# A change to a kernel

A Trainium2 kernel in Tile. Each change is traced through the code before it is run; then its result is given, and at the end why.

## The inputs

From the reference program:

~~~python
D_MODEL = 2048
BATCH = 1
SEQ = 512
DEPTH = 2
N_MIXERS = 2
N_RET_LAYERS = (DEPTH + 1) // 2
N_MLA_LAYERS = DEPTH // 2
EPS = 1e-6
ROPE_BASE = 10000.0
BLOCK = 128
RET_HEADS = 8
RET_DK = D_MODEL // RET_HEADS
RET_DV = 2 * RET_DK
RET_WIDTH = RET_HEADS * RET_DV
RET_QK = RET_HEADS * RET_DK
RET_IN = 2 * RET_QK + 2 * RET_WIDTH
MLA_HEADS = 16
MLA_NOPE = 128
MLA_ROPE = 64
MLA_V = 128
MLA_Q_RANK = 512
MLA_KV_RANK = 512
MLA_WIDTH = MLA_HEADS * MLA_V
MLA_IN = MLA_Q_RANK + MLA_KV_RANK + MLA_ROPE + MLA_WIDTH
kernel_name = "hybrid_retention_mla_adaln"
_drawn_inputs = setup_inputs
def setup_inputs(seed: int = 0) -> dict:
    key = jax.random.key(seed)
    ks = jax.random.split(key, 18)
    def w(k, shape, fan_in, gain=1.0):
        return jax.random.normal(k, shape, jnp.float32) * (gain * fan_in ** -0.5)
    def gain(k, shape):
        return 1.0 + 0.05 * jax.random.normal(k, shape, jnp.float32)
    x = jax.random.normal(ks[0], (BATCH, SEQ, D_MODEL), jnp.float32)
    c = jax.random.normal(ks[1], (BATCH, D_MODEL), jnp.float32)
    start = jax.random.randint(ks[2], (BATCH, 1), 0, 1024, dtype=jnp.int32)
    positions = start + jnp.arange(SEQ, dtype=jnp.int32)[None, :]
    return {
        "x": x,
        "c": c,
        "positions": positions,
        "ada_w": w(ks[3], (DEPTH, D_MODEL, 3 * D_MODEL), D_MODEL, 0.5),
        "ada_b": 0.01 * jax.random.normal(ks[4], (DEPTH, 3 * D_MODEL), jnp.float32),
        "norm_g": gain(ks[5], (DEPTH, D_MODEL)),
        "ret_w_in": w(ks[6], (N_RET_LAYERS, D_MODEL, RET_IN), D_MODEL),
        "ret_gn_g": gain(ks[7], (N_RET_LAYERS, RET_WIDTH)),
        "ret_w_out": w(ks[8], (N_RET_LAYERS, RET_WIDTH, D_MODEL), RET_WIDTH),
        "mla_w_in": w(ks[9], (N_MLA_LAYERS, D_MODEL, MLA_IN), D_MODEL),
        "mla_q_norm_g": gain(ks[10], (N_MLA_LAYERS, MLA_Q_RANK)),
        "mla_w_uq": w(ks[11], (N_MLA_LAYERS, MLA_Q_RANK, MLA_HEADS * (MLA_NOPE + MLA_ROPE)), MLA_Q_RANK),
        "mla_kv_norm_g": gain(ks[12], (N_MLA_LAYERS, MLA_KV_RANK)),
        "mla_w_ukv": w(ks[13], (N_MLA_LAYERS, MLA_KV_RANK, MLA_HEADS * (MLA_NOPE + MLA_V)), MLA_KV_RANK),
        "mla_w_out": w(ks[14], (N_MLA_LAYERS, MLA_WIDTH, D_MODEL), MLA_WIDTH),
        "final_norm_g": gain(ks[15], (D_MODEL,)),
    }
def setup_inputs(seed=0):
    import zlib
    import numpy as np
    out = dict(_drawn_inputs(seed))
    spreads = {}
    factors = {'ada_b': 5.757,
     'norm_g': 2.897,
     'ret_gn_g': 5.685,
     'mla_q_norm_g': 8.0,
     'mla_kv_norm_g': 8.0}
    for name, (base, spread) in spreads.items():
        noise = np.random.default_rng([zlib.crc32(name.encode()), seed]).standard_normal(out[name].shape)
        drawn = base * np.exp(spread * noise) if base else spread * noise
        out[name] = jnp.asarray(drawn.astype(out[name].dtype))
    for name, factor in factors.items():
        out[name] = (out[name] * factor).astype(out[name].dtype)
    return out
~~~

## The kernel

This version passes the check below. Parts that the changes do not touch are left out, as marked.

~~~python
import math
from contextlib import ExitStack, contextmanager
import concourse.bass as bass
import concourse.tile as tile
from concourse import mybir
from concourse.masks import make_causal_mask, make_identity
from concourse._compat import with_exitstack
F32 = mybir.dt.float32
F32R = mybir.dt.float32r
I32 = mybir.dt.int32
AF = mybir.ActivationFunctionType
ALU = mybir.AluOpType
AX = mybir.AxisListType
P = 128
T = 512
NT = T // P
D = 2048
KD = D // P
# ... lines 19 to 62 left out
):
    nc = tc.nc
    PE, ACT, DVE, POOL = nc.tensor, nc.scalar, nc.vector, nc.gpsimd
    x = x[0]
    w_ret_in, w_ret_out = ret_w_in[0], ret_w_out[0]
    w_mla_in, w_uq, w_ukv, w_mla_out = mla_w_in[0], mla_w_uq[0], mla_w_ukv[0], mla_w_out[0]
    base = ctx.enter_context(tc.tile_pool(name="base", bufs=1))
    psum = ctx.enter_context(tc.tile_pool(name="psum", bufs=4, space=bass.MemoryType.PSUM))
    dram = ctx.enter_context(tc.tile_pool(name="dram", bufs=1, space=bass.MemoryType.DRAM))
# ... lines 72 to 75 left out
    sg2_d = dram.tile([D, T], F32, name="sg2_d")
    o2_d = dram.tile([D, T], F32, name="o2_d")
    c_d = dram.tile([1, D], F32, name="c_d")
    def big(name, dt=F32R):
        return base.tile([P, 2, T], dt, tag="big", bufs=16, name=name)
    def k4(name, dt=F32R):
        return base.tile([P, 2, T], dt, tag="k4", bufs=8, name=name)
    def k4b(name, dt=F32R):
        return base.tile([P, 2, T], dt, tag="k4b", bufs=4, name=name)
    def tmp(name, shape=(P, T)):
        return base.tile(list(shape), F32, tag="tmp", bufs=6, name=name)
    def acc(name):
        return psum.tile([P, T], F32, tag="acc", bufs=4, name=name)
    def aux(name):
        return psum.tile([P, T], F32, tag="aux", bufs=4, name=name)
    def small(name, n=1):
        return base.tile([P, n], F32, tag="small", bufs=24, name=name)
# ... lines 93 to 103 left out
        DVE.tensor_scalar(out=v, in0=src, scalar1=mul, scalar2=EPS, op0=ALU.mult, op1=ALU.add)
        r = small(f"{name}_r", n)
        POOL.tensor_tensor(out=r, in0=v, in1=mhalf[:, :n], op=ALU.pow)
# ... lines 107 to 123 left out
    def rows(w, u, n, c0, cn):
# ... lines 125 to 168 left out
    POOL.dma_start(vcol, vecs)
# ... lines 170 to 172 left out
    qn_c, kvn_c = vcol[:, 128:132], vcol[:, 132:136]
# ... lines 174 to 178 left out
    def modulate(i, ps_shift, ps_scale, k0, n):
        if ps_shift is not None:
            DVE.tensor_add(b_col[i][:, k0 : k0 + n], ps_shift, bias_c[i][:, k0 : k0 + n])
        if ps_scale is not None:
            s = small(f"mod{i}_{k0}", n)
            DVE.tensor_add(s, ps_scale, bias_c[i][:, KD + k0 : KD + k0 + n])
            return DVE.scalar_tensor_tensor(
                out=a_col[i][:, k0 : k0 + n], in0=s, scalar=1.0,
                in1=norm_c[i][:, k0 : k0 + n], op0=ALU.add, op1=ALU.mult,
            )
    def make_h(i, kt, src, dst):
        sc, bi = a_col[i][:, kt : kt + 1], b_col[i][:, kt : kt + 1]
        ACT.activation(dst[:, 0, :], src, AF.Identity, bias=bi, scale=sc)
        hf = tmp(f"h{i}_{kt}f")
# ... lines 193 to 196 left out
    def rotary_tables(cos, sin, col, signed, name, queue):
        pos_i = base.tile([P, T], I32, tag="tmp", bufs=6, name=f"{name}_pi")
        queue.dma_start(pos_i, positions.rearrange("o t -> (o t)").partition_broadcast(P))
        r, k, kh = sin, cos, pos_i.bitcast(F32)
        yield
        DVE.tensor_copy(r, pos_i)
        DVE.tensor_scalar(out=r, in0=r, scalar1=rt[:, col : col + 1], scalar2=None, op0=ALU.mult)
        magic = 1.5 * 2.0**23
        DVE.tensor_scalar(out=k, in0=r, scalar1=1.0 / (2 * math.pi), scalar2=magic, op0=ALU.mult, op1=ALU.add)
        DVE.tensor_scalar(out=k, in0=k, scalar1=-magic, scalar2=None, op0=ALU.add)
        yield
        DVE.tensor_scalar(out=kh, in0=k, scalar1=magic * 2048, scalar2=None, op0=ALU.add)
        DVE.tensor_scalar(out=kh, in0=kh, scalar1=-magic * 2048, scalar2=None, op0=ALU.add)
        DVE.tensor_sub(k, k, kh)
        yield
        rest, step = 2 * math.pi, 2.0**-9
        for _ in range(4):
            part = math.floor(rest / step) * step
            rest -= part
            step *= 2.0**-12
            for q in (kh, k):
                DVE.scalar_tensor_tensor(out=r, in0=q, scalar=-part, in1=r, op0=ALU.mult, op1=ALU.add)
            yield
        lim = 3.1415925
        DVE.tensor_scalar(out=r, in0=r, scalar1=lim, scalar2=-lim, op0=ALU.min, op1=ALU.max)
        DVE.scalar_tensor_tensor(out=k, in0=r, scalar=-1.0, in1=r, op0=ALU.mult, op1=ALU.max)
        yield
        ACT.activation(sin, r, AF.Sin)
        ACT.activation(cos, k, AF.Sin, bias=rt[:, 3:4], scale=-1.0)
        if signed:
            DVE.tensor_scalar(out=sin, in0=sin, scalar1=rt[:, 2:3], scalar2=None, op0=ALU.mult)
        yield
    def head_units(w, n_units, c0, cn, name, kn=2):
        return [
            (
                lambda u=u: load_w([(whole, rows(w, u, kn, c0, cn))], kn, cn, f"{name}_{u}"),
# ... lines 233 to 238 left out
    def qk_parts(h, u):
        return [
            (lambda raw: raw[:, :, 0:256], rows(w_ret_in, u, 2, h * 256, 256)),
            (lambda raw: raw[:, :, 256:512], rows(w_ret_in, u, 2, 2048 + h * 256, 256)),
# ... lines 243 to 245 left out
    NU = KD // 2
# ... lines 247 to 254 left out
    def first_load(kind, u):
        cn = 512
        tags = (("k4b", 4), ("k4b", 4)) if kind == "g" else (("whi", 3), ("wlo", 3))
        raw = big(f"{kind}0_{u}_raw", F32) if u == 0 else base.tile(
            [P, 2, cn], F32, tag="raw", bufs=3, name=f"{kind}0_{u}_raw"
        )
        c0 = {"v": 4096, "g": 8192}.get(kind)
        for dst, src in qk_parts(0, u) if kind == "qk" else [(whole, rows(w_ret_in, u, 2, c0, cn))]:
            nc.sync.dma_start(dst(raw), src)
        def prepare():
            hl = [base.tile([P, 2, cn], F32R, tag=t, bufs=n, name=f"{kind}0_{u}_{t}{i}") for i, (t, n) in enumerate(tags)]
# ... lines 266 to 269 left out
    def load_mod(kt, s):
        aw = l0p.tile([P, D], F32, tag="aw", bufs=4, name=f"aw_{kt}_{s}")
        n = 2 if kt == 0 else 1
        for j in range(n):
            cols = slice(j * D // n, (j + 1) * D // n)
            nc.sync.dma_start(aw[:, cols], ada_t[0, s * D + kt * P : s * D + (kt + 1) * P, cols])
        return aw
    mods = {}
    mod_halves = {}
    def sum_mod(kt, s, half=None):
        aw, n = mods[kt, s], 1 if half is None else 2
# ... lines 281 to 283 left out
        cols = slice(j * D // n, (j + 1) * D // n)
        DVE.scalar_tensor_tensor(
            out=aw[:, cols], in0=aw[:, cols], scalar=1.0, in1=c_all[:, cols], op0=ALU.mult, op1=ALU.mult,
            accum_out=col[:, j : j + 1],
# ... lines 288 to 294 left out
    def make_first(kt):
# ... lines 296 to 302 left out
        dst, src = big(f"hT_{kt}"), xT[kt // 2][:, kt % 2, :]
# ... lines 304 to 306 left out
        hf = tmp(f"h0_{kt}f")
        queued(lambda: ACT.activation(hf, src, AF.Identity, bias=bi, scale=sc))
        return lambda: DVE.tensor_sub(dst[:, 1, :], hf, dst[:, 0, :].bitcast(F32))
    def swap(old, new):
        if old is not None:
            partial[old] = []
            for b, ps in enumerate(banks[old]):
                keep = l0p.tile([P, T], F32, tag="part", bufs=5, name=f"part_{old}_{len(loaded)}_{b}")
# ... lines 315 to 317 left out
        for b, keep in enumerate(partial.pop(new, ())):
            ACT.copy(banks[new][b], keep)
    def products(kind, kt):
        for late in (False, True):
            for b in range(first_sets[kind][0]):
                product(kind, kt, b, late)
    def product(kind, kt, b, late):
        lhs, rhs = first_sets[kind][1](loaded[kind, kt // 2], kt, b)
        passes = [(0, 0), (0, 1), (1, 0)]
        low = passes.pop(2 if kind == "v" else 1)
        for i, j in (low,) if late else passes:
            PE.matmul(
                banks[kind][b], lhs[i], rhs[j], start=kt == 0 and i + j == 0, stop=kt == KD - 1 and late,
                skip_group_check=True,
            )
    def bank_products(kind, u):
        for b in range(first_sets[kind][0]):
            for kt in (2 * u, 2 * u + 1):
                for late in (False, True):
                    product(kind, kt, b, late)
    A_, V_, T_, S_ = (getattr(mybir.EngineType, e) for e in ("Activation", "DVE", "PE", "SP"))
    @contextmanager
    def behind(*engines):
        with ExitStack() as stack:
            for e in engines:
                ins = next((i for i in reversed(nc.cur_bb.bb.instructions) if i.engine == e), None)
                if ins is not None:
                    stack.enter_context(tc.issue_after(ins))
            yield
    def queued(fn, *args):
        with behind(A_, V_, T_, S_):
            return fn(*args)
    H = T // 2
    def sums_tile(n, more):
        shape = [P, 2, 2, H]
        if n < 8:
            return base.tile(shape, F32R, tag="k4", bufs=8, name=f"sums_{n}")
        if n < 12:
            return base.tile(shape, F32R, tag="k4b", bufs=4, name=f"sums_{n}")
        return more(shape, f"sums_{n}")
    def form_sums(u, acts, sums, staged, more, late=False):
        e, o = (tmp(f"h_{2 * u + i}_f") for i in range(2))
        for f, kt in ((e, 2 * u), (o, 2 * u + 1)):
            DVE.tensor_add(f, acts[kt][:, 0, :].bitcast(F32), acts[kt][:, 1, :].bitcast(F32))
        f = staged(f"sums_{u}_f")
        DVE.tensor_add(f[0][:, 0, :], e[:, H:], o[:, H:])
        DVE.tensor_sub(f[0][:, 1, :], f[0][:, 0, :], e[:, :H])
        DVE.tensor_sub(f[1][:, 0, :], e[:, :H], e[:, H:])
        DVE.tensor_sub(f[1][:, 1, :], o[:, :H], f[0][:, 1, :])
        def part():
            for i in range(2):
                s = sums[2 * u + i] = sums_tile(2 * u + i, more)
                split(f[i], s[:, :, 0, :], s[:, :, 1, :])
        if late:
            return part
        part()
    def staged0(name):
        f = base.tile([P, 4, H], F32, tag="k4b", bufs=4, name=name)
        return f[:, 0:2, :], f[:, 2:4, :]
    xs = [[big(f"x_{t}_{j}", F32) for j in range(2)] for t in range(NT)]
    for t in range(NT):
        for j in range(2):
            nc.sync.dma_start(
                xs[t][j], x[t * P : (t + 1) * P, j * 1024 : (j + 1) * 1024].rearrange("p (a b) -> p a b", a=2)
            )
    prepares = {}
    def load_first(kind, u):
# ... lines 385 to 393 left out
    c_all = l0p.tile([P, D], F32, name="c_all")
    queued(ACT.dma_start, c_all[0:1, :], c)
    queued(ACT.dma_start, rt, rot_c)
    queued(ACT.activation, small("silu_first"), ones[:, 0:1], AF.Silu)
    c_ps = [acc(f"c_ps{j}") for j in range(4)]
    for j, ps in enumerate(c_ps):
        queued(PE.matmul, ps, ones[0:1, :], c_all[0:1, j * T : (j + 1) * T], True, True)
    def silu(j):
        ACT.activation(c_all[:, j * T : (j + 1) * T], c_ps[j], AF.Silu)
# ... lines 403 to 405 left out
    def square(t):
        ACT.activation(k4b(f"x_sq_{t}_0", F32), xs[t][0], AF.Square, accum_out=ss[t][:, 0:1])
        DVE.scalar_tensor_tensor(
            out=k4b(f"x_sq_{t}_1", F32), in0=xs[t][1], scalar=1.0, in1=xs[t][1], op0=ALU.mult, op1=ALU.mult,
            accum_out=ss[t][:, 1:2],
# ... lines 411 to 413 left out
        norm[t] = rsqrt(s1, 1, 1.0 / D, f"x_{t}")
    diags = []
    def diagonal(t):
        diags.append(l0p.tile([P, P], F32, tag="diag", bufs=4, name=f"x_diag{t}"))
        DVE.tensor_scalar(out=diags[t], in0=ident, scalar1=norm[t], scalar2=None, op0=ALU.mult)
# ... lines 419 to 431 left out
    for t in range(NT):
        queued(square, t)
        queued(silu, t)
        if t == 0:
            queued(
                lambda: DVE.scalar_tensor_tensor(
                    out=bias1, in0=bias_c[0][:, KD:], scalar=1.0, in1=norm_c[0], op0=ALU.add, op1=ALU.mult
# ... lines 439 to 443 left out
    POOL.dma_start(c_d, c_all[0:1, :])
# ... lines 445 to 452 left out
    factors = tmp("x_factors")
# ... lines 454 to 465 left out
    late = {}
    sums1 = {}
    def prepare_ahead(u, first=None):
# ... lines 469 to 481 left out
        late[u] = queued(prepares[there, u])
        queued(low)
        queued(sum_mod, 2 * u + 1, 1)
    def prepare_behind(u):
        low = queued(make_first, 2 * u + 1)
        queued(late[u])
# ... lines 488 to 491 left out
    for half in range(2):
# ... lines 493 to 520 left out
    late[1] = queued(prepares["v", 1])
# ... lines 522 to 525 left out
    for u in range(1, NU):
        here, there = ("v", "qk") if u % 2 == 0 else ("qk", "v")
        more = u + 1 < NU
# ... lines 529 to 536 left out
        elif more:
# ... lines 538 to 549 left out
        if more:
# ... lines 551 to 553 left out
        else:
            for b, ps in enumerate(banks["qk"]):
                st = tmp(f"qk0_st{b}")
                queued(ACT.copy, st, ps)
                POOL.dma_start(qk_d[b * P : (b + 1) * P, :], st)
# ... lines 559 to 561 left out
            for n, t in enumerate(ret_tables):
                POOL.dma_start(tables_d[n * P : (n + 1) * P, :], t)
            sum_parts = [queued(form_sums, n, hT, sums1, staged0, None, True) for n in range(2)]
            for b, ps in enumerate(banks["g"]):
                st = tmp(f"g0_st{b}")
# ... lines 567 to 573 left out
    def keep_rows(ps, dst_d, r0, name, func=AF.Identity, own=None):
        st = lpp.tile([P, T], F32, tag="st", bufs=2, name=name) if own is None else own(name)
        ACT.activation(st, ps, func)
        POOL.dma_start(dst_d[r0 : r0 + P, :], st)
    def form(acts, sums, n, u, b):
# ... lines 579 to 591 left out
    def plain_steps(nu, kn, parts, cn, name, take, n, lhs, rhs, evac, seeded=False, **kw):
        banks = {}
        def step(u):
# ... lines 595 to 604 left out
            def multiply():
# ... lines 606 to 636 left out
    def seven_steps(h, block, form, raw_tile, part_tiles, finish, rows):
        x_, s_, y_, z_, m1, m4, m5 = ([None] * 2 for _ in range(7))
# ... lines 639 to 648 left out
        def step(second, u):
# ... lines 650 to 685 left out
            def multiply():
# ... lines 687 to 713 left out
    def seven_rows_steps(name, load_half, acts, sums, raw_tile, part_tiles, finish, rows):
        x_, s_, y_, z_, m1, m4, m5 = ([] for _ in range(7))
# ... lines 716 to 737 left out
        def step(second, u):
# ... lines 739 to 774 left out
            def multiply():
# ... lines 776 to 801 left out
    def heads_steps(h):
        wvg = w_ret_in[:, 4096:12288].rearrange("k (j n) -> k j n", j=2)
        def finish(x_, s_, y_, m4, m5):
            for b in range(2):
                keep_rows(x_[b], v_d, h * T + b * P, f"v{h}_st{b}")
            for b in range(2):
                keep_rows(s_[b], g_d, h * T + b * P, f"g{h}_st{b}", AF.Silu, tmp)
            for b in range(2):
                r0 = h * T + (2 + b) * P
                DVE.tensor_add(m4[b], m4[b], y_[b])
                POOL.dma_start(v_d[r0 : r0 + P, :], m4[b])
                DVE.tensor_add(m5[b], m5[b], y_[b])
                ACT.activation(m5[b], m5[b], AF.Silu)
                POOL.dma_start(g_d[r0 : r0 + P, :], m5[b])
# ... lines 816 to 820 left out
    sums2 = {}
# ... lines 822 to 829 left out
        return lpp.tile(shape, F32R, tag="sums", bufs=4, name=name)
# ... lines 831 to 834 left out
    def qk_steps(h):
        def load_half(u, odd_, j):
            c0 = j * 2048 + h * 256
            return w_ret_in[:, c0 : c0 + 256].rearrange("(u i e p) n -> u e p i n", i=2, e=2, p=P)[u, odd_]
        def finish(x, s, y, m4, m5):
            def store(j, half, t):
                r0 = (4 * h + 2 * j) * P
                POOL.dma_start(
                    qk_d[r0 : r0 + 2 * P, half * H : (half + 1) * H].rearrange("(b p) n -> p b n", p=P),
                    t.rearrange("p (b n) -> p b n", b=2),
                )
            for j, ps in enumerate((x, s)):
                st = lpp.tile([P, T], F32, tag="st", bufs=2, name=f"qk{h}_st{j}")
                ACT.copy(st, ps)
                store(j, 0, st)
            for j, m in enumerate((m4, m5)):
                DVE.tensor_add(m, m, y)
                store(j, 1, m)
# ... lines 853 to 856 left out
    for h in range(1, RH):
        if h == 1:
            steps += plain_steps(
# ... lines 860 to 862 left out
                sums=lambda u: {0: 2, 1: 3, 2: 4, 4: 5, 5: 6, 6: 7}.get(u),
# ... lines 864 to 867 left out
    def later_modulation(pieces, silu_c, pool, buffers):
        n = 0
        for i, sect, part in pieces:
            name = f"mod_{i}_{sect}_{part}"
            mc = base.tile([P, 2, 8], F32, tag="mod_c", bufs=2, name=f"{name}_c")
            for b in range(8):
                for j in range(2):
                    tag, bufs = buffers[n % len(buffers)]
                    n += 1
                    aw = pool.tile([P, 2, T], F32, tag=tag, bufs=bufs, name=f"{name}_{b}{j}")
                    r0 = sect * D + (8 * part + b) * P
                    nc.sync.dma_start(
                        aw, ada_t[i, r0 : r0 + P, j * 1024 : (j + 1) * 1024].rearrange("p (a n) -> p a n", a=2)
                    )
                    def add(aw=aw, j=j, b=b, mc=mc, what=(i, sect, part)):
                        DVE.scalar_tensor_tensor(
                            out=aw, in0=aw, scalar=1.0, in1=silu_c[j], op0=ALU.mult, op1=ALU.mult,
                            accum_out=mc[:, j, b : b + 1],
                        )
                        if b == 7 and j == 1:
                            use_modulation(*what, mc)
                    yield add
    def use_modulation(i, sect, part, mc):
        both = small(f"mod_{i}_{sect}_{part}_s", 8)
        DVE.tensor_add(both, mc[:, 0, :], mc[:, 1, :])
        if sect == 2:
            cols = slice(part * 8, part * 8 + 8)
            DVE.tensor_add(gate_c[i][:, cols], both, gate_bias[i][:, cols])
        else:
            modulate(i, both if sect == 0 else None, both if sect == 1 else None, part * 8, 8)
    def load_c(pool, tag, bufs):
        halves_ = [pool.tile([P, 2, T], F32, tag=tag, bufs=bufs, name=f"c_{tag}{j}") for j in range(2)]
        for j, half in enumerate(halves_):
            nc.sync.dma_start(
                half.rearrange("p a n -> p (a n)"),
                c_d[0:1, j * 1024 : (j + 1) * 1024].rearrange("o n -> (o n)").partition_broadcast(P),
            )
        return halves_
# ... lines 906 to 919 left out
    pools = {}
    def l1_tile(tag, bufs, name, shape=(P, T), dt=F32):
        return pools["l1"].tile(list(shape), dt, tag=tag, bufs=bufs, name=name)
# ... lines 923 to 934 left out
    def retention(h, own, own2=None):
        raws, sg, qk, v, s_hl, aside, ys, yn = {}, [], [], [], [], {}, [], []
# ... lines 937 to 950 left out
                sg.append(l1_tile("sg", 5, f"sg_{h}_{j}"))
# ... lines 952 to 965 left out
        def decay_scores():
            for m, ps in enumerate(aside["s"]):
                n = T - m * P
                st = tmp(f"s_{h}_{m}f")
# ... lines 970 to 989 left out
        def group_norm():
            stats = small(f"bn_{h}", 2 * NT)
            for i in range(NT):
                st = l1_tile("st6", 4, f"st_{h}_{i}", (P, 6))
# ... lines 994 to 1090 left out
    def x1_out(r, b, half=None):
# ... lines 1092 to 1118 left out
    def o1_product(n, w, kt, ki, b, r, c0=0, cols=slice(0, T), last=False):
# ... lines 1120 to 1127 left out
    def round_steps(n, r, done):
        res = []
        for u in range(NU1):
            w, unit = o1_unit(n, r, u, 2, T)
            step = Step()
            step.units = [unit]
            def multiply(u=u, w=w):
# ... lines 1135 to 1159 left out
        for r, after in zip(cols, [*cols[1:], None]):
# ... lines 1161 to 1164 left out
    def outs(r, blocks, half=None):
        late = None
        for b in blocks:
# ... lines 1168 to 1170 left out
            late = add
# ... lines 1172 to 1187 left out
    for u in range(4):
        step = Step()
        step.units = [[wide[0]], [wide[1]], [wide[2], wide[4]], [wide[3], wide[5]]][u]
        step.units = [unit for _, unit in step.units]
        step.multiply = lambda u=u: [o1_product(3, wide[u][0], u, 0, b, r, r * T) for r, b in order]
# ... lines 1193 to 1207 left out
    h2 = [None] * KD
    def h2_pair(u, half):
        cols = slice(half * H, (half + 1) * H)
        sides = []
        for kt in (2 * u, 2 * u + 1):
            t = tmp(f"h2f_{half}_{kt}")[:, :H]
            DVE.scalar_tensor_tensor(
                out=t, in0=x1[u][:, kt % 2, cols], scalar=a_col[1][:, kt : kt + 1], in1=norm2["r"][:, cols],
                op0=ALU.mult, op1=ALU.mult,
            )
            if h2[kt] is None:
                h2[kt] = big(f"h2_{kt}")
            hi, lo = (h2[kt][:, a, cols] for a in range(2))
# ... lines 1221 to 1228 left out
    def h2_pairs(*which):
        late = None
        for u, half in which:
            lows = h2_pair(u, half)
            if late is not None:
                late()
            late = lows
        late()
    late_sums = []
    def out_behind(r, b, half):
        late_sums.append(x1_out(r, b, half))
        if len(late_sums) > 1:
            late_sums.pop(0)()
# ... lines 1242 to 1261 left out
    def tail3():
# ... lines 1263 to 1272 left out
        queued(late_sums.pop(0))
    for i, (multiply, follow) in enumerate(
# ... lines 1275 to 1278 left out
    ):
        step = Step(multiply=multiply, follow=follow)
        step.units = [wide[u][1] for u in (6, 7)] if i == 0 else []
        block.append(step)
    def write_whole(b):
        some = o1_in[3, 0][0]
        o1_banks[3, 2, b] = aux(f"o1_3_2_{b}")
        PE.matmul(o1_banks[3, 2, b], some[:, 0, 0:P], some[:, 0, :], start=True, stop=True)
    for b in range(4):
        block[2].beside["multiply"].append(lambda b=b: write_whole(b))
        block[3].beside["form"].append(lambda b=b: ACT.copy(o1_banks[3, 2, b], x1_block(b, 2)))
        block[5].beside["form"].append(lambda b=b: seed(3, 0, b))
        block[0].beside["load"].append(lambda b=b: load_residual(3, b, "vr"))
        block[2].beside["load"].append(lambda b=b: load_residual(2, b, "ld"))
        block[5].beside["load"].append(lambda b=b: load_residual(0, b, "vr"))
        block[9].beside["load"].append(lambda b=b: load_residual(1, b, "ld"))
    steps += block
    for h, pieces in enumerate(heads):
        place(pieces, steps, n_p + 16 * (h // 2) + 4 * (h % 2))
    mla_tables = []
    def next_tables():
        if not mla_tables:
            pair = [rot(pools["l1"], f"mla_{n}") for n in ("cos", "sin")]
            mla_tables.extend((rotary_tables(*pair, 1, True, "mla", nc.sync), pair))
        if next(mla_tables[0], 0) == 0:
            for n, t in enumerate(mla_tables[1]):
                POOL.dma_start(tables_d[(2 + n) * P : (3 + n) * P, :], t)
    for i in range(10):
        steps[n_p + 65 + i].beside["form"].append(next_tables)
# ... lines 1308 to 1310 left out
    def l2_tile(tag, bufs, name, shape=(P, T), dt=F32):
        return pools["l2"].tile(list(shape), dt, tag=tag, bufs=bufs, name=name)
    def g2_steps(gi, **kw):
        def evac(b, ps):
            sgs = l2_tile("sg", 3, f"sgs_{gi}_{b}")
            ACT.activation(sgs, ps, AF.Silu)
            r0 = (gi * 4 + b) * P
            POOL.dma_start(sg2_d[r0 : r0 + P, :], sgs)
        return plain_steps(
            8, 2, lambda u: [(whole, rows(w_mla_in, u, 2, 1088 + gi * 512, 512))], 512, f"g2_{gi}", acc, 4,
            lambda w, ki, kt, b: w_block(w, ki, b), lambda w, ki, kt, b: act_row(h2[kt]), evac, **kw,
        )
    ga = g2_steps(0, seeded=True)
    def ga_half(u, th):
# ... lines 1325 to 1327 left out
        cols = slice(th * H, (th + 1) * H)
        hi, lo = ga[u].w["hl"]
        for ki in range(2):
            for b in range(4):
                o = ga[0].banks[b][:, cols]
                for i, (w, a) in enumerate(((hi, 0), (hi, 1), (lo, 0))):
                    PE.matmul(
                        o, w[:, ki, b * P : (b + 1) * P], h2[2 * u + ki][:, a, cols],
                        start=u + th + ki + i == 0, stop=False, skip_group_check=True,
                    )
    def kr_load():
        kr["raw"] = base.tile([P, KD, 64], F32, tag="raw", bufs=3, name="kr_raw")
        nc.sync.dma_start(kr["raw"], w_mla_in[:, 1024:1088].rearrange("(k p) n -> p k n", p=P))
    def kr_prepare():
        kr["w"] = [base.tile([P, 8, 2, 64], F32R, tag="k4b", bufs=4, name=f"kr_w{i}") for i in range(2)]
        for i, w in enumerate(kr["w"]):
            split(kr["raw"][:, 8 * i : 8 * i + 8, :], w[:, :, 0, :], w[:, :, 1, :])
    def kr_products():
        kr["ps"] = aux("kr_ps")
        for kt in range(KD):
            for a in range(2):
                PE.matmul(
                    kr["ps"], kr["w"][kt // 8][:, kt % 8].rearrange("p j n -> p (j n)"), h2[kt][:, a, :],
                    start=kt + a == 0, stop=kt == KD - 1 and a == 1,
                )
    def kr_sum():
        other, kr["sum"] = tmp("kr_other"), l2_tile("o2", 2, "kr_sum")
# ... lines 1355 to 1357 left out
    def rope_quads(ps, t1, name):
        sw = tmp(f"{name}_sw")
# ... lines 1360 to 1365 left out
    def kr_rope():
        kr["f"] = rope_quads(kr["sum"], l2_tile("o2", 2, "kr_f"), "kr")
# ... lines 1368 to 1379 left out
    front[0].multiply = front0
    front[1].multiply = lambda: (ga_half(2, 0), ga_half(0, 1), queued(h2_pairs, (3, 0), (3, 1), (4, 0)))
    front[2].multiply = lambda: (ga_half(1, 1), ga_half(2, 1), queued(h2_pairs, (4, 1), (5, 0), (5, 1)))
    steps += front + ga[3:]
    ga[3].beside["form"].append(lambda: h2_pairs((6, 0), (6, 1)))
    ga[4].beside["form"].append(lambda: h2_pairs((7, 0), (7, 1)))
    ga[6].units.append((kr_load, kr_prepare))
    ga[6].beside["multiply"].append(kr_products)
    ga[7].beside["form"].append(kr_sum)
    g1 = g2_steps(1)
    g1[0].beside["form"].append(kr_rope)
    steps += g1
    def staged2(name):
        f = [l2_tile("pp", 5, f"{name}{i}", (P, 2, H)) for i in range(2)]
        return f
    def more2(shape, name):
        return l2_tile("pt", 4, name, shape, F32R)
    for u, step in enumerate((ga[5], ga[7], g1[0], g1[2], g1[3], g1[5], g1[6], g1[7])):
        step.beside["form"].append(lambda u=u: form_sums(u, h2, sums2, staged2, more2))
    latent = {}
    def latent_rows(x_, s_, y_, m4, m5):
        for n, tag, bufs in (("q", "pp", 5), ("kv", "sg", 3)):
            latent[n] = [l2_tile(*(("pp", 5) if n == "q" or t == 3 else ("sg", 3)), f"{n}_{t}") for t in range(NT)]
        for n, ps in (("q", x_), ("kv", s_)):
            for b in range(2):
                ACT.copy(latent[n][b], ps[b])
        for b in range(2):
            DVE.tensor_add(latent["q"][2 + b], m4[b], y_[b])
            DVE.tensor_add(latent["kv"][2 + b], m5[b], y_[b])
    qn_s = base.tile([P, NT], F32, name="qn_s")
    def latent_norm(n):
        if n == "q":
            DVE.tensor_scalar(out=qn_s, in0=qn_c, scalar1=192.0**-0.5, scalar2=None, op0=ALU.mult)
        ss = small(f"ss_{n}", NT)
        for t in range(NT):
            ACT.activation(tmp(f"{n}_sq{t}"), latent[n][t], AF.Square, accum_out=ss[:, t : t + 1])
        latent[n, "r"] = rsqrt(ss, NT, 1.0 / 512, f"{n}_r")
    def latent_scale(n):
        for t in range(NT):
            r, v = latent[n, "r"][:, t : t + 1], latent[n][t]
            if t % 2:
                ACT.activation(v, v, AF.Identity, scale=r)
            else:
                DVE.tensor_scalar(out=v, in0=v, scalar1=r, scalar2=None, op0=ALU.mult)
    def latent_transposes(n):
        latent[n, "ps"] = []
        for j in range(4):
            ps = aux(f"{n}T_{j}")
            for t in range(NT):
                PE.transpose(ps[:, t * P : (t + 1) * P], latent[n][t][:, j * P : (j + 1) * P], ident)
            latent[n, "ps"].append(ps)
    def latent_parts(n, g_c):
        latent[n, "T"] = []
        for j, ps in enumerate(latent[n, "ps"]):
            dst = k4(f"{n}T_{j}")
            ACT.activation(dst[:, 0, :], ps, AF.Identity, scale=g_c[:, j : j + 1])
            DVE.scalar_tensor_tensor(
                out=dst[:, 1, :], in0=ps, scalar=g_c[:, j : j + 1], in1=dst[:, 0, :].bitcast(F32),
                op0=ALU.mult, op1=ALU.subtract,
            )
            latent[n, "T"].append(dst)
    wc = w_mla_in[:, 0:1024].rearrange("k (j n) -> k j n", j=2)
    turns2 = turns(
        ((lambda: pools["l2"], "bw", 2), (lambda: base, "raw", 3)),
        ((lambda: pools["l2"], ("bm", "bm"), 2), *3 * ((lambda: base, ("whi", "wlo"), 3),)),
    )
    steps += seven_steps(
# ... lines 1447 to 1458 stand in the diff
    def parted(src, hi, lo):
        ACT.copy(hi, src)
        return lambda: DVE.tensor_sub(lo, src, hi.bitcast(F32))
    def rope_swap(ps, name):
        sw = tmp(f"{name}_sw")
        for qd in range(4):
            ACT.copy(sw[32 * qd : 32 * qd + 32, :], ps[32 * (qd ^ 1) : 32 * (qd ^ 1) + 32, :])
        return sw
    def rope_own(ps, name):
        t1 = tmp(f"{name}_t1")
        DVE.tensor_mul(t1, ps, rotary2[0])
        return t1
# ... lines 1471 to 1482 left out
    def unit_load(kind, pr, u):
# ... lines 1484 to 1486 left out
        nc.sync.dma_start(raw, rows(w, u, 2, pr * cn, cn))
    def unit_prepare(kind, pr, u):
        raw = unit_raw.pop((kind, pr, u))
        cn, tags = (384, (("whi", 3), ("wlo", 3))) if kind == "uq" else (512, 2 * (("k4b", 4),))
        hi, lo = unit_parts[kind, pr, u] = [
            base.tile([P, 2, cn], F32R, tag=t, bufs=n, name=f"{kind}_{pr}_{u}_{i}") for i, (t, n) in enumerate(tags)
# ... lines 1493 to 1508 left out
    def units_ahead():
        with behind(S_):
            while unit_state[0] < min(unit_state[1] + 3, len(unit_order)):
                unit_load(*unit_order[unit_state[0]])
                unit_state[0] += 1
    def next_unit(kind):
# ... lines 1515 to 1518 left out
        def late():
            queued(low)
            units_ahead()
        return late
    def uq_products(pr, b):
        ps = heads2[pr]["uq", b] = acc(f"uq_{pr}_{b}")
        for kt in range(4):
            mm3(ps, w_block(unit_parts["uq", pr, kt // 2], kt % 2, b), act_row(latent["q", "T"][kt]), kt == 0, kt == 3)
    def uk_products(pr, b):
        ps = heads2[pr]["uk", b] = acc(f"uk_{pr}_{b}")
        for kt in range(4):
            w = tuple(a[:, kt % 2, b * 256 : b * 256 + P] for a in unit_parts["ukv", pr, kt // 2])
            mm3(ps, w, act_row(latent["kv", "T"][kt]), kt == 0, kt == 3)
    def uv_products(pr, j):
        ps = heads2[pr]["uv", j] = acc(f"uv_{pr}_{j}")
        for t in (2 * j, 2 * j + 1):
            for kt in range(4):
# ... lines 1536 to 1539 left out
                mm3(o, act_block(latent["kv", "T"][kt], t), w, kt == 0, kt == 3)
    def part_pair(pr, key, b):
        dst = heads2[pr][key, b, "T"] = big(f"{key}T_{pr}_{b}")
        return parted(heads2[pr][key, b], dst[:, 0, :], dst[:, 1, :])
    def part_values(pr, j):
        v = base.tile([P, 2, 2, 256], F32R, tag="big", bufs=16, name=f"v2_{pr}_{j}")
        heads2[pr]["v", j] = v
        return parted(heads2[pr]["uv", j].rearrange("p (t n) -> p t n", t=2), v[:, :, 0, :], v[:, :, 1, :])
    def attend(h):
        pr, s = h // 2, h % 2
        own = heads2[pr]
        ps, p_, nb, pt, side = [], [], [], [], {}
# ... lines 1552 to 1558 left out
        def exps(i):
            n = (i + 1) * P
            if i == 0:
                side["sm"] = small(f"sm_{h}", NT)
                if s == 0:
                    p_.extend(l2_tile("pp", 5, f"p_{h}_{j}") for j in range(NT))
                else:
                    both = [l2_tile("bm", 2, f"p_{h}_{j}", (P, 2, T)) for j in range(2)]
# ... lines 1567 to 1570 left out
            ACT.activation(p_[i][:, :n], ps[i][:, :n], AF.Exp, bias=nb[i], accum_out=side["sm"][:, i : i + 1])
# ... lines 1572 to 1574 left out
        def normalise():
            for i in range(NT):
# ... lines 1577 to 1579 left out
                else:
                    DVE.tensor_scalar(out=v, in0=v, scalar1=r, scalar2=None, op0=ALU.mult)
# ... lines 1582 to 1589 left out
        def split_pt(j):
            w = 256 if j == 2 else 512
            pt.append(l2_tile("pt", 4, f"pt_{h}_{j}", (P, 2, T), F32R))
            return parted(side["pT"][j][:, :w], pt[j][:, 0, :w], pt[j][:, 1, :w])
        def load_gate():
            side["sg"] = l2_tile("sg", 3, f"sg2_{h}")
            nc.sync.dma_start(side["sg"], sg2_d[h * P : (h + 1) * P, :])
        def values():
            po = side["o"] = aux(f"o_{h}")
            for m in range(NT):
                j, o = place[m]
                w = T - m * P
                mm3(
                    po[:, m * P :], tuple(own["v", m // 2][:, m % 2, a, s * P : (s + 1) * P] for a in range(2)),
                    (pt[j][:, 0, o : o + w], pt[j][:, 1, o : o + w]), m == 0, m == NT - 1,
                )
        def result():
            o2 = l2_tile("o2", 2, f"o2_{h}")
# ... lines 1608 to 1618 stand in the diff
            queued(lg1)
        low = next_unit("ukv")
        if here:
            for i in range(NT):
                queued(sc0, i)
            for i in range(NT):
                queued(ex0, i)
        low()
        if here:
            no0()
        queued(uq_products, nx, 2)
        if here:
# ... lines 1631 to 1634 left out
        t1 = queued(rope_own, both["uq", 2], f"qr_{nx}")
# ... lines 1636 to 1639 left out
        for b in range(2):
            queued(uq_products, nx, b)
        sw = queued(rope_swap, both["uq", 2], f"qr_{nx}")
        low = queued(part_pair, nx, "uq", 0)
        queued(rope_turn, t1, sw)
        queued(low)
        low = queued(part_pair, nx, "uq", 1)
# ... lines 1647 to 1650 left out
        both["qr"] = big(f"qr_{nx}")
# ... lines 1652 to 1654 left out
        queued(rope_lows, t1, both["qr"])
        for b in range(2):
            queued(uk_products, nx, b)
            low = queued(part_pair, nx, "uk", b)
            low_w = next_unit("uq")
            queued(low)
            low_w()
        if here:
            queued(va0)
            queued(re0)
            queued(tr1)
            for low in [queued(sp1, j) for j in range(3)]:
# ... lines 1667 to 1672 stand in the diff
            queued(re1)
    def krope_parts():
        krope.append(big("kr"))
        split(kr["f"], krope[0][:, 0, :], krope[0][:, 1, :])
    first = Step(multiply=lambda: (queued(krope_parts), attention_step(-1)))
    first.units = [unit("ukv", 0, 0)]
    steps[-1].units += [unit("uq", 0, u) for u in range(2)]
    steps.append(first)
    for pr in range(NPR - 1):
        steps.append(Step(multiply=lambda pr=pr: attention_step(pr)))
    def all_rows():
        pieces = [(0, 2, 0), (0, 2, 1), (1, 0, 0)]
        yield from later_modulation(pieces, load_c(lpp, "bm", 2), lpp, [("bw", 2)])
        while "l1" not in pools:
            yield None
# ... lines 1688 to 1698 stand in the diff
    def prepare_for(i):
        units = steps[i].units if i < len(steps) else ()
        with behind(V_, A_):
            for _, prepare in units:
                prepare()
        return len(units)
    with behind(S_):
        for load in loads[:3]:
            load()
    n_loaded = 3
    n_prepared = prepare_for(0)
    for part in sum_parts:
        queued(part)
    for b in range(4):
        queued(keep_rows, v0[b], v_d, b * P, f"v0_st{b}", AF.Identity, in_turn(b))
    for i, step in enumerate(steps):
        if i == n_p:
            lp.__exit__(None, None, None)
            l1 = tc.tile_pool(name="l1", bufs=1)
            pools["l1"] = l1.__enter__()
        if i == n_l2:
            l1.__exit__(None, None, None)
            l2 = tc.tile_pool(name="l2", bufs=1)
            pools["l2"] = l2.__enter__()
        with behind(S_):
            while n_loaded < min(n_prepared + 3, len(loads)):
                loads[n_loaded]()
                n_loaded += 1
            if i in (n_p, n_l2):
                pool, tables, n0 = (pools["l1"], rotary, 0) if i == n_p else (pools["l2"], rotary2, 2)
                for n, name in enumerate(("cos", "sin")):
                    tables.append(rot(pool, f"{name}_{n0}"))
                    nc.sync.dma_start(tables[n], tables_d[(n0 + n) * P : (n0 + n + 1) * P, :])
            for load in step.beside["load"]:
                load()
        n_prepared += prepare_for(i + 1)
        with behind(V_, A_):
            for form_ in step.beside["form"]:
                form_()
        with behind(T_):
            step.multiply()
        with behind(T_):
            for multiply in step.beside["multiply"]:
                multiply()
        with behind(V_, A_):
# ... lines 1744 to 1748 left out
            if step.sums is not None:
                form_sums(step.sums, hT, sums1, staged1, more1)
        if i + 1 < len(steps):
            for _ in range(steps[i + 1].rows):
                with behind(S_):
                    fetched += [(i, f) for f in (next(later, None),) if f is not None]
        with behind(V_, A_, T_):
            step.follow()
    for add in [add for _, add in fetched] + list(later):
        add()
    l2p = pools["l2"]
# ... lines 1760 to 1767 left out
    def transposed(pieces):
        pieces[3]()
        for j in range(3):
            pieces[4](j)()
    def valued(pieces):
        pieces[6]()
        pieces[7]()
    scored(last[0])
    l2_hooks = {
        0: lambda: scored(last[1]), 1: lambda: transposed(last[0]),
        2: lambda: (valued(last[0]), transposed(last[1])), 3: lambda: valued(last[1]),
    }
# ... lines 1780 to 1787 stand in the diff
            nc.sync.dma_start(o2_in[u], o2_d[u * 2 * P : (u + 1) * 2 * P, :].rearrange("(k p) n -> p k n", p=P))
        own = big if (r, u) == (2, KD // 2 - 1) else k4b
        hi, lo = own(f"o2_h{r}_{u}"), own(f"o2_l{r}_{u}")
        split(o2_in[u], hi, lo)
        return hi, lo
    o2_split = {}
    def o2_unit(r, u, kn, cn, where=None):
        wt = load_w([(whole, rows(w_mla_out, u, kn, r * T, cn))], kn, cn, f"o2_w{r}_{u}", where=where)
        k = r, u * kn // 2
        if k not in o2_split:
            o2_split[k] = o2_parts(*k)
# ... lines 1799 to 1801 left out
    def o2_out(kt, ps, half=None):
        cols = slice(0, T) if half is None else slice(half * H, (half + 1) * H)
        if kt not in o2_res:
            tag, bufs = ("sg", 3) if kt >= 13 else ("pp", 5)
# ... lines 1806 to 1808 left out
        DVE.scalar_tensor_tensor(
            out=v, in0=ps[:, cols], scalar=gate_c[1][:, kt : kt + 1], in1=o2_res[kt][:, cols],
            op0=ALU.mult, op1=ALU.add,
        )
        sq = ss2 if kt == 0 else tmp(f"x2_sq{kt}_{half}")[:, cols]
# ... lines 1814 to 1838 left out
    for u in range(KD):
        w = o2_unit(2, u, 1, 2 * T, 2 * (("big", 16),) if KD - 4 <= u < KD - 2 else None)
# ... lines 1841 to 1845 left out
    def o2_end(b, half):
        for u, w in ends:
            o2_product(u, w, b, slice(half * H, (half + 1) * H))
    late2 = []
    def out_end(b, half):
        late2.append(queued(o2_out, 8 + b, banks2[b], half))
        if len(late2) > 1:
            queued(late2.pop(0))
    def factor_sums(half, more=None):
        for i, ss in enumerate((ss2,) if more is None else (ss2[:, half * H :], more)):
            for t in range(2):
                o = (2 * half + t if more is None else t) * P
                PE.matmul(
                    sums2_[:, 2 * half + t : 2 * half + t + 1], ss[:, o : o + P], crow, start=i + t == 0,
                    stop=i == 1 or more is None, skip_group_check=True,
                )
    def factor_root(half):
        norm2["f", half] = rsqrt(sums2_[:, 2 * half : 2 * half + 2], 2, 1.0 / D, f"x2_{half}")
    def factor_diagonals(half):
        diag = norm2["fd"] = tmp(f"x2_{half}_diag")
        for t in range(2):
            DVE.tensor_scalar(
                out=diag[:, t * P : (t + 1) * P], in0=ident, scalar1=norm2["f", half][:, t : t + 1], scalar2=None,
                op0=ALU.mult,
# ... lines 1870 to 1872 left out
    def final(half, j, engine=DVE, factor=None):
        cols = slice(half * H, (half + 1) * H)
        y = base.tile([P, 2, H], F32, tag="big", bufs=16, name=f"y_{half}_{j}")
        f = factor2[:, cols] if factor is None else factor
        engine.tensor_mul(y, x2[j][:, :, cols], f.unsqueeze(1).to_broadcast([P, 2, H]))
# ... lines 1878 to 1884 left out
    for b in range(8):
# ... lines 1886 to 1889 left out
        if b == 4:
            factor2 = acc("x2_r")
            queued(factor_spread, 0)
            near = tmp("x2_near")[:, :H]
            queued(ACT.copy, near, factor2[:, :H])
            stores = [final(0, j, POOL, near) for j in (6, 7)]
        queued(o2_end, b, 1)
        if b in (0, 7):
            queued(late2.pop(0))
# ... lines 1899 to 1907 left out
    def turn(t, q):
        ps = (acc, aux)[2 <= len(turned) < 6](f"y_ps_{t}_{q}")
        for i in range(4):
            kt = 4 * q + i
            PE.transpose(ps[:, i * P : (i + 1) * P], x2[kt // 2][:, kt % 2, H + t * P : H + (t + 1) * P], ident)
        turned.append((t, q, ps))
    def scaled(n):
        t, q, ps = turned[n]
        y = base.tile([P, 2, H], F32, tag="big", bufs=16, name=f"y_1_{t}_{q}").rearrange("p a n -> p (a n)")
# ... lines 1917 to 1919 left out
        else:
            DVE.tensor_scalar(out=y, in0=ps, scalar1=r, scalar2=None, op0=ALU.mult)
        nc.sync.dma_start(out_rows[t, :, q * T : (q + 1) * T], y)
    last_squares = late2.pop(0).squares
# ... lines 1924 to 1939 left out
    l2.__exit__(None, None, None)
# ... lines 1941 to 1944 left out
def kernel(**inputs):
# ... lines 1946 to 1948 left out
    from concourse import mybir as _mybir
    from concourse.bass_utils import run_bass_kernel_spmd as _run
# ... lines 1951 to 1957 left out
    vecs = [
        b[0][: 2 * D], b[1][: 2 * D], n[0], n[1], inputs["ret_gn_g"][0], inputs["mla_q_norm_g"][0],
        inputs["mla_kv_norm_g"][0], b[0][2 * D :], b[1][2 * D :], inputs["final_norm_g"],
# ... lines 1961 to 1965 left out
        args.append(nc.dram_tensor(name, a.shape, _mybir.dt.from_np(a.dtype), kind="ExternalInput").ap())
# ... lines 1967 to 1971 left out
    halves = [y[0].transpose(3, 0, 2, 1).reshape(T // 2, D), y[1].reshape(T // 2, D)]
    return _np.ascontiguousarray(_np.concatenate(halves).reshape(1, T, D))
~~~

## The check

Each version is built for the chip and then run in the instruction-level simulator with its race detector on. The run must end, and the outputs must be finite and agree with the reference within bounds. A version can fail by a data race, a semaphore race, a deadlock, NaN or inf, wrong values, a read of memory that it has not written, or a refusal by the build. The simulator fills memory that was never written with NaN and refuses most reads of bytes that still belong to an earlier tile. Tile gives a tile its slot at its first write; tiles of one tag take their slots in the order in which the code first writes them, while other ready work may be reordered; a deadlock over slots is found when the kernel is built.

## Change 1, to the kernel above

~~~diff
--- before.py
+++ after.py
@@ -1447,12 +1447,32 @@
         "c", lambda kt, j: wc[kt * P : (kt + 1) * P, j, :], lambda n, u, b: form(h2, sums2, n, u, b), *turns2,
         latent_rows, lambda second, u: 0,
     )
-    g23 = g2_steps(2, rows=lambda u: 2) + g2_steps(3, rows=lambda u: 2)
-    for i, n, g_c in ((0, "q", qn_s), (1, "kv", kvn_c)):
-        g23[i].beside["form"].append(lambda n=n: latent_norm(n))
-        g23[i + 1].beside["form"].append(lambda n=n: latent_scale(n))
-        g23[2 + 2 * i].beside["multiply"].append(lambda n=n: latent_transposes(n))
-        g23[3 + 2 * i].beside["form"].append(lambda n=n, g_c=g_c: latent_parts(n, g_c))
+    def g2_seven(gi):
+        def load_half(u, odd_, j):
+            c0 = 1088 + gi * T + j * H
+            return w_mla_in[:, c0 : c0 + H].rearrange("(u i e p) n -> u e p i n", i=2, e=2, p=P)[u, odd_]
+        def finish(x, s, y, m4, m5):
+            def store(j, half, t):
+                r0 = (gi * 4 + 2 * j) * P
+                POOL.dma_start(
+                    sg2_d[r0 : r0 + 2 * P, half * H : (half + 1) * H].rearrange("(b p) n -> p b n", p=P),
+                    t.rearrange("p (b n) -> p b n", b=2),
+                )
+            for j, ps in enumerate((x, s)):
+                st = l2_tile("sg", 3, f"sgs_{gi}_{j}")
+                ACT.activation(st, ps, AF.Silu)
+                store(j, 0, st)
+            for j, m in enumerate((m4, m5)):
+                DVE.tensor_add(m, m, y)
+                ACT.activation(m, m, AF.Silu)
+                store(j, 1, m)
+        return seven_rows_steps(f"g2{gi}", load_half, h2, sums2, *turns2, finish, lambda second, u: 0)
+    g23 = g2_seven(2) + g2_seven(3)
+    for n, g_c, at in (("q", qn_s, (0, 1, 3, 4)), ("kv", kvn_c, (1, 4, 5, 6))):
+        g23[at[0]].beside["form"].append(lambda n=n: latent_norm(n))
+        g23[at[1]].beside["form"].append(lambda n=n: latent_scale(n))
+        g23[at[2]].beside["multiply"].append(lambda n=n: latent_transposes(n))
+        g23[at[3]].beside["form"].append(lambda n=n, g_c=g_c: latent_parts(n, g_c))
     steps += g23
     NPR = MH // 2
     heads2, krope = {}, []
@@ -1608,11 +1628,34 @@
             DVE.tensor_mul(o2, side["o"], side["sg"])
             POOL.dma_start(o2_d[h * P : (h + 1) * P, :], o2)
         return scores, exps, lambda: (queued(reciprocals), queued(normalise)), transposes, split_pt, load_gate, values, result
+    gate_c_half = {}
+    gate_sums = [base.tile([P, 2, 8], F32, tag="mod_c", bufs=2, name=f"gate_sums{i}") for i in range(2)]
+    def gate_load(part, n):
+        j, b = n // 8, n % 8
+        if b == 0:
+            half = gate_c_half[j] = big(f"c_gate{part}{j}", F32)
+            nc.sync.dma_start(
+                half.rearrange("p a n -> p (a n)"),
+                c_d[0:1, j * 1024 : (j + 1) * 1024].rearrange("o n -> (o n)").partition_broadcast(P),
+            )
+        aw = l2_tile("bw", 2, f"mod_gate_{part}{b}{j}", (P, 2, T))
+        r0 = 2 * D + (8 * part + b) * P
+        nc.sync.dma_start(aw, ada_t[1, r0 : r0 + P, j * 1024 : (j + 1) * 1024].rearrange("p (a n) -> p a n", a=2))
+        return aw, part, j, b, gate_c_half[j]
+    def gate_sum(aw, part, j, b, c_half):
+        DVE.scalar_tensor_tensor(
+            out=aw, in0=aw, scalar=1.0, in1=c_half, op0=ALU.mult, op1=ALU.mult,
+            accum_out=gate_sums[part][:, j, b : b + 1],
+        )
+        if (j, b) == (1, 7):
+            use_modulation(1, 2, part, gate_sums[part])
     def attention_step(pr):
         nx = pr + 1
         here = [attend(2 * pr + s) for s in range(2)] if pr >= 0 else ()
         both = heads2[nx] = {}
         units_ahead()
+        with behind(S_):
+            sums = [gate_load(0, 2 * nx + i) for i in range(2)]
         if here:
             (sc0, ex0, no0, tr0, sp0, lg0, va0, re0), (sc1, ex1, no1, tr1, sp1, lg1, va1, re1) = here
             queued(lg0)
@@ -1667,6 +1710,7 @@
                 queued(low)
         for j in range(2):
             queued(uv_products, nx, j)
+            queued(gate_sum, *sums[j])
             queued(queued(part_values, nx, j))
         if here:
             queued(va1)
@@ -1688,11 +1732,6 @@
         l1p = pools["l1"]
         pieces = [(1, 0, 1), (1, 1, 0), (1, 1, 1)]
         yield from later_modulation(pieces, load_c(l1p, "odd1", 2), l1p, [("odd0", 2)])
-        while "l2" not in pools:
-            yield None
-        yield from later_modulation(
-            [(1, 2, n) for n in range(2)], load_c(base, "k4b", 4), pools["l2"], [("bw", 2), ("pt", 4), ("pt", 4)]
-        )
     later = all_rows()
     loads = [load for step in steps for load, _ in step.units]
     fetched = []
@@ -1780,8 +1819,15 @@
     x2 = [k4(f"x2_{j}", F32) for j in range(KD // 2)]
     ss2 = l2p.tile([P, T], F32, tag="o2", bufs=2, name="x2_ss")
     o2_in, o2_res = {}, {}
+    gate_pending, gate_n = [], [0, 0]
     def o2_hooks(i):
         l2_hooks.get(i, lambda: None)()
+        while gate_pending:
+            gate_sum(*gate_pending.pop())
+        for _ in range(1 + i % 2 if 3 < i < 15 and i > gate_n[1] else 0):
+            gate_pending.insert(0, gate_load(1, gate_n[0]))
+            gate_n[0] += 1
+        gate_n[1] = i
     def o2_parts(r, u):
         if u not in o2_in:
             o2_in[u] = big(f"o2_in{u}", F32)
~~~

### Trace

1. The diff, hunk by hunk.
 - Hunk 1: `g2_steps(2)` and `g2_steps(3)` become `g2_seven(2) + g2_seven(3)`. It touches `h2` (tag `big`), `sums2` (tags `k4`, `k4b`, `pt`), `turns2` (`bw`, `raw`, `bm`, `whi`, `wlo`), PSUM, `sg` and DRAM `sg2_d`. The latent hooks move to q at 0, 1, 3, 4 and kv at 1, 4, 5, 6.
 - Hunk 2: adds `gate_load`, `gate_sum` and `gate_sums` (tag `mod_c`, 2 slots). Tags `big` and `bw`, with two loads per attention step.
 - Hunk 3: two `gate_sum` calls per attention step.
 - Hunk 4: removes the layer-2 gate pieces from `all_rows`.
 - Hunk 5: `o2_hooks` loads and sums part 1 of the gate.

2. Addresses of `g2_seven`. `c0 = 1088 + gi * T + j * H` gives 2112 for gi=2, j=0 and 2880 for gi=3, j=1. The last block ends at 3136, which equals MLA_IN (512+512+64+2048). The row view has u=4, i=2, e=2, p=128, so 2048 rows. The store row `(gi * 4 + 2 * j) * P` is 1024 first and 1792 last, and two 128-row blocks end at 2048. Each store writes half the columns, and the four stores of one gi cover 512 rows by 512 columns. In bounds and complete.

3. Is `finish` legal? `x` and `s` are evacuated by ACT with Silu into `sg` tiles. `m4` and `m5` get `y` added on DVE and are then activated in place. The DMAs read `st` and `m`. The same two tiles are DMA sources in `qk_steps`, which shows they lie in SBUF, since DMA has no route to PSUM. The call passes `h2, sums2, *turns2, finish, rows` against `acts, sums, raw_tile, part_tiles, finish, rows`, so the arguments line up.

4. Slots of `sg`: `latent_rows` puts kv 0 to 2 in `sg` (3 of 3), and kv 3 with q 0 to 3 in `pp` (5 of 5). The first `finish` needs `sg`, so the kv transposes must precede it. The step count of `seven_rows_steps` is left out, so this is not decided here.

5. What else holds slots while `g23` runs? `sums2` used to be read only by the latent `seven_steps` before `g23`; the removed `g2_steps` read only `act_row(h2[kt])`. Now both `g2_seven` calls take `sums2`. `form_sums` fills it for u=0..7, so 16 tiles, through `sums_tile`:
 - `if n < 8: return base.tile(shape, F32R, tag="k4", bufs=8, ...)`: sums 0 to 7 take 8 of 8 slots of `k4`;
 - sums 8 to 11 take 4 of 4 slots of `k4b`;
 - sums 12 to 15 take 4 of 4 slots of `pt`.
 All of them stay live until their last reader, which is now in `g2_seven(3)`.

6. Who writes `k4` inside `g23`? `latent_parts` does: `dst = k4(f"{n}T_{j}")`, followed by `ACT.activation(dst[:, 0, :], ps, ...)`. It needs four slots for q at `g23[4]` form and four more for kv at `g23[6]` form. The 8 slots belong to sums 0 to 7. Could some be free by step 4? The second call has the same form as the first and again multiplies over all of K, so it needs the sums again. Its steps follow all of the first call's steps. Even with only four steps per call, step 4 would be its first step and later u would still be to come. A slot for each of qT_0 to qT_3 and kvT_0 to kvT_3 would need all eight sums finished. The body that reads `sums` is left out, but the signature and its use in `qk_steps` with `sums1` show that this is what the operand is for.

7. Can the write be postponed until `g23` is over? The main loop runs forms under `with behind(V_, A_)`, and `prepare_for(i + 1)` runs under the same. The weight splits of later steps therefore queue on ACT and DVE behind the stalled `ACT.activation` of `latent_parts`. PE needs those splits to run later steps, and only those steps release the sums. The cycle is: qT write, slot of a sum, PE products of the second call, weight parts, ACT queue, qT write.

8. A second arm closes the same cycle through PSUM. `latent_transposes("q")` takes `aux` 4 of 4, read only by `latent_parts("q")`. `latent_transposes("kv")` at step 5 needs four `aux` banks, and PE work is chained by `behind(T_)`. PE would stall on those banks before reaching the later products. Moving the ACT work alone does not free it.

9. Gate part 0. `gate_load(0, 2 * nx + i)` for nx=0..7 gives n=0,1 first, 8,9 at nx=4, and 14,15 last. j=n//8 and b=n%8 name each of 16 columns once, and `(j, b) == (1, 7)` comes last. The row `2 * D + (8 * part + b) * P` matches `sect * D + ...` of the removed pieces. `bw` has 2 slots for two loads, and both are read by `gate_sum` before the next step's loads in code order.

10. Slots of `big` in attention: `kr` 1, the c half 1, and per pair uqT 2, ukT 2, qr 1, values 2, so 7. Two pairs give 14, and 16 in all, which fits 16. `c_gate01` comes at nx=4, after the last sum that reads `c_gate00` at nx=3.

11. Gate part 1. `1 + i % 2` over i=4..14 gives 6 evens times 1 plus 5 odds times 2, which is 16. `insert(0)` with `pop()` is first in, first out, and at most two are pending against 2 `bw` slots. The calls of `o2_hooks` are left out. If i ran 0 to 15 once, the last sums would fall at i=15, before columns 8 to 15 of the gate are used in the final round.

12. Hunk 4: an exhausted generator gives None, which `if f is not None` filters. `list(later)` is then empty. `mod_c` has only the layer-1 pieces ahead of it, and `h2` already needs those.

13. Weighing: addresses, counts and gate bookkeeping hold on the printed lines. The prolonged life of `sums2` does not: it owns all eight `k4` slots while the latent parts, ordered in the middle of `g23`, ask for eight. This holds on every schedule the ordering edges allow, and would be found when slots are assigned. The forecast is a deadlock over the `k4` slots at the build.

Verdict before the run: it deadlocks (chance of passing: 6 in 100).

### Result

The version deadlocked.

~~~text
DeadlockException: Deadlock detected!
Tile qT_0_14776 (needed by I-14777, InstActivation from kernel.py::1435) is waiting for a slot of tag 'k4' of pool 'base' (bufs=8); all of that tag's slots are held by sums_0_13308, sums_1_13311, sums_2_13424, sums_3_13427, sums_4_13491, sums_5_13494, sums_6_13571, sums_7_13574.
Tile kvT_0_14881 (needed by I-14882, InstMatmult from kernel.py::1429) is waiting for a slot of tag 'aux' of pool 'psum' (bufs=4); all of that tag's slots are held by qT_0_14736, qT_1_14741, qT_2_14746, qT_3_14751.
Tile g23_02o_r_14967 (needed by I-14968, InstDMACopy from kernel.py::748) is waiting for a slot of tag 'bw' of pool 'l2' (bufs=2); all of that tag's slots are held by g23_00o_r_14833, g23_01o_r_14904.
If the tiles on a line above must be live at the same time, raise bufs= for their tag or give some of them another tag.
  line 2014, in kernel: with _tile.TileContext(nc) as tc:
~~~

## Trying a fix

Steps 6 to 8 found it: `qT_0` waits for `k4` behind `sums_0` to `sums_7`, `kvT_0` for `aux` behind `qT_0` to `qT_3`. The transposed latents can follow the last sums products; parked `kv` rows then keep `sg`, so `finish` needs another tag.

~~~diff
--- before.py
+++ after.py
@@ -1460,5 +1460,5 @@
                 )
             for j, ps in enumerate((x, s)):
-                st = l2_tile("sg", 3, f"sgs_{gi}_{j}")
+                st = l2_tile("o2", 2, f"sgs_{gi}_{j}")
                 ACT.activation(st, ps, AF.Silu)
                 store(j, 0, st)
@@ -1469,9 +1469,8 @@
         return seven_rows_steps(f"g2{gi}", load_half, h2, sums2, *turns2, finish, lambda second, u: 0)
     g23 = g2_seven(2) + g2_seven(3)
-    for n, g_c, at in (("q", qn_s, (0, 1, 3, 4)), ("kv", kvn_c, (1, 4, 5, 6))):
+    for n, at in (("q", (0, 1)), ("kv", (1, 4))):
         g23[at[0]].beside["form"].append(lambda n=n: latent_norm(n))
         g23[at[1]].beside["form"].append(lambda n=n: latent_scale(n))
-        g23[at[2]].beside["multiply"].append(lambda n=n: latent_transposes(n))
-        g23[at[3]].beside["form"].append(lambda n=n, g_c=g_c: latent_parts(n, g_c))
+    g23[-1].beside["multiply"].append(lambda: latent_transposes("q"))
     steps += g23
     NPR = MH // 2
@@ -1719,5 +1718,8 @@
         krope.append(big("kr"))
         split(kr["f"], krope[0][:, 0, :], krope[0][:, 1, :])
-    first = Step(multiply=lambda: (queued(krope_parts), attention_step(-1)))
+    first = Step(multiply=lambda: (
+        queued(latent_transposes, "kv"), queued(krope_parts), queued(latent_parts, "kv", kvn_c), attention_step(-1),
+    ))
+    first.beside["form"].append(lambda: latent_parts("q", qn_s))
     first.units = [unit("ukv", 0, 0)]
     steps[-1].units += [unit("uq", 0, u) for u in range(2)]
~~~

The q transposes follow the final products on PE, and every `k4` write now comes after the last reader of the sums, so no later product waits on it. The `kv` transposes get `aux` once the q transposes are read. `finish` has one free `o2` slot beside `kr_f`, emptied by its own DMA. The risk is a second fault in left-out lines, chiefly the `big` slots of gate part 1, whose surroundings are not printed. Chance of passing: 66 in 100.

The patched version passed the check.

The run confirms that the latent parts and `finish` find slots; the patched version was not run on a chip. The patch cures the fault and gives up the interleaving of the latent transposes and parts with the products of `g23`. "every `k4` write" is too wide: only the eight latent tiles' writes moved behind the sums' readers. One free `o2` slot was a guess over left-out lines, and no run tested that line alone.

## Why change 1 failed

The deciding rule is that a tile gets its slot at its first write, in code order within a tag, as stated under "The check"; a slot comes back only after its tile's last access. Before the change the sums' readers ended with the latent `seven_steps`, ahead of `g23`, and the plain `g2_steps` read `h2` directly, so `latent_parts` found `k4` free in the middle of `g23`.

On a chip. The build stops while the instructions are being ordered, so no program exists and nothing reaches a chip.

The trace in hindsight. Steps 5 to 7 decided it, and step 8's `aux` arm is the message's second line. The `bw` line was not named as an arm.

Step 12 is false: "`mod_c` has only the layer-1 pieces ahead of it". The printed lists are `(0, 2, 0), (0, 2, 1), (1, 0, 0)` and `(1, 0, 1), (1, 1, 0), (1, 1, 1)`: six pieces, two of them with index 0.

Step 6 inferred the reads of `sums` inside a left-out body; the message supports it. Step 11 assumed the calls of `o2_hooks`; the pass shows no fault there. Step 4 left `sg` open; the first result does not settle it, and the patched version takes `o2` there.

To carry over. When a block in the middle of a tiled schedule becomes a new reader of tiles that fill a tag, list every other tile of that tag first written before the new last read, and check whether the work that would free the slots waits for the stalled write, through a queue, through data or through the slots of another tag.
